# A change to a kernel

A Trainium2 kernel in raw Bass. Each change is traced through the code before it is run; then its result is given, and at the end why.

## The inputs

From the reference program:

~~~python
D_MODEL = 1024
BATCH = 1
SEQ = 1024
DEPTH = 1
HEAD_DIM = 64
DSA_HEADS = 8
IDX_HEADS = 8
IDX_DIM = 64
TOPK_MAX = 256
SWA_HEADS = 8
SWA_KV_HEADS = 2
WINDOW = 128
BLOCK = 128
MEM_TOKENS = 256
MEM_HEADS = 4
MEM_HEAD_DIM = D_MODEL // MEM_HEADS
D_MIX = (DSA_HEADS + SWA_HEADS) * HEAD_DIM
D_FF = 4 * D_MODEL
ROPE_THETA = 10000.0
LN_EPS = 1e-5
DEEPNORM_ALPHA = (2.0 * DEPTH) ** 0.25
DEEPNORM_BETA = (8.0 * DEPTH) ** -0.25
IN_SIZES = (DSA_HEADS * HEAD_DIM, HEAD_DIM, HEAD_DIM,
            IDX_HEADS * IDX_DIM, IDX_DIM, IDX_HEADS,
            SWA_HEADS * HEAD_DIM, SWA_KV_HEADS * HEAD_DIM, SWA_KV_HEADS * HEAD_DIM)
IN_COLS = sum(IN_SIZES)
kernel_name = "hymba_dsa_swa_sink_deepnorm_layer"
_drawn_inputs = setup_inputs
def setup_inputs(seed: int = 0) -> dict:
    key = jax.random.key(seed)
    ks = jax.random.split(key, 20)
    f32 = jnp.float32
    n = lambda k, shape, s: jax.random.normal(k, shape, f32) * s
    x = n(ks[0], (BATCH, SEQ, D_MODEL), 1.0)
    mem = n(ks[1], (BATCH, MEM_TOKENS, D_MODEL), 1.0)
    positions = jnp.broadcast_to(jnp.arange(SEQ, dtype=jnp.int32)[None, :], (BATCH, SEQ))
    return {
        "x": x,
        "mem": mem,
        "positions": positions,
        "w_in": n(ks[2], (DEPTH, D_MODEL, IN_COLS), D_MODEL ** -0.5),
        "b_in": n(ks[3], (DEPTH, IN_COLS), 0.01),
        "swa_sinks": n(ks[4], (DEPTH, SWA_HEADS), 0.5),
        "w_o": n(ks[5], (DEPTH, D_MIX, D_MODEL), D_MIX ** -0.5 * DEEPNORM_BETA),
        "ln1_g": 1.0 + n(ks[6], (DEPTH, D_MODEL), 0.02),
        "ln1_b": n(ks[7], (DEPTH, D_MODEL), 0.02),
        "wq_mem": n(ks[8], (DEPTH, D_MODEL, D_MODEL), D_MODEL ** -0.5),
        "wk_mem": n(ks[9], (DEPTH, D_MODEL, D_MODEL), D_MODEL ** -0.5),
        "wv_mem": n(ks[10], (DEPTH, D_MODEL, D_MODEL), D_MODEL ** -0.5),
        "wo_mem": n(ks[11], (DEPTH, D_MODEL, D_MODEL), D_MODEL ** -0.5 * DEEPNORM_BETA),
        "ln2_g": 1.0 + n(ks[12], (DEPTH, D_MODEL), 0.02),
        "ln2_b": n(ks[13], (DEPTH, D_MODEL), 0.02),
        "w_up": n(ks[14], (DEPTH, D_MODEL, D_FF), D_MODEL ** -0.5 * DEEPNORM_BETA),
        "w_down": n(ks[15], (DEPTH, D_FF, D_MODEL), D_FF ** -0.5 * DEEPNORM_BETA),
        "ln3_g": 1.0 + n(ks[16], (DEPTH, D_MODEL), 0.02),
        "ln3_b": n(ks[17], (DEPTH, D_MODEL), 0.02),
    }
def setup_inputs(seed=0):
    import zlib
    import numpy as np
    out = dict(_drawn_inputs(seed))
    spreads = {}
    factors = {'b_in': 8.0,
     'swa_sinks': 8.0,
     'ln1_g': 2.723,
     'ln1_b': 2.851,
     'ln2_g': 7.972,
     'ln2_b': 7.419,
     'ln3_g': 8.168,
     'ln3_b': 8.213}
    for name, (base, spread) in spreads.items():
        noise = np.random.default_rng([zlib.crc32(name.encode()), seed]).standard_normal(out[name].shape)
        drawn = base * np.exp(spread * noise) if base else spread * noise
        out[name] = __import__('jax').numpy.asarray(drawn.astype(out[name].dtype))
    for name, factor in factors.items():
        out[name] = (out[name] * factor).astype(out[name].dtype)
    return out
~~~

## The kernel

This version passes the check below. Parts that the changes do not touch are left out, as marked.

~~~python
import numpy as np
import concourse.bass as bass
from concourse import mybir
from concourse.alu_op_type import AluOpType as ALU
from contextlib import ExitStack
F32 = mybir.dt.float32
F32R = mybir.dt.float32r
I32 = mybir.dt.int32
U8 = mybir.dt.uint8
U16 = mybir.dt.uint16
BF16 = mybir.dt.bfloat16
ACT = mybir.ActivationFunctionType
AX = mybir.AxisListType
P = 128
SEQ = 1024
D = 1024
FF = 4096
HEAD = 64
HEADS = 8
MEM = 256
MEM_HEADS = 4
MEM_HEAD = D // MEM_HEADS
TOPK = 256
NT = SEQ // P
NK = D // P
HALF = 512
ALPHA = 2.0 ** 0.25
LN_EPS = 1e-5
SCALE = HEAD ** -0.5
# ... lines 30 to 32 left out
FIRST_TOPK_TILE = TOPK // P
V_COLS = HEADS + HEAD + 2 * HEAD
CHUNK = 2048
PIECES = 4
C_V, C_K, C_IQ, C_SQ, C_DQ = 0, 1, 2, 4, 6
C_MEM = 8
# ... lines 39 to 42 left out
N_FF = FF // 256
# ... lines 44 to 56 left out
ROPE = rope_units()
N_HALVES = 2 * len(ROPE)
N_ROPE_INDEX = 2 + 4
N_ROPE_SWA = N_ROPE_INDEX + 4
INDEX_HALF = 2 * N_ROPE_INDEX + 3
BESIDE_HALF = INDEX_HALF + (NT - FIRST_TOPK_TILE)
WIDE_HALF = BESIDE_HALF + 1
# ... lines 64 to 68 left out
    BIAS_COLUMN[("sq", _m)] = 10 + 2 * _m
# ... lines 70 to 89 stand in the diff
T_SWA = 0
# ... lines 91 to 97 left out
N_SEL = NT - FIRST_TOPK_TILE
# ... lines 99 to 112 stand in the diff
    total, at, steps = MEM_HEADS * sum(cost), 0, {}
# ... lines 114 to 122 left out
    last = {}
    for r, (c, _, _) in enumerate(ROPE):
        last[c] = ("A", A_ROPE + 2 * r + 1)
# ... lines 126 to 140 left out
def build_layer(nc, a):
    def place(name, shape, dtype, kb):
        return nc.alloc_sbuf_tensor_at(name, shape, dtype, offset=base + int(kb * 1024))
    base = (nc.sbuf_base + 63) // 64 * 64
    ctx = ExitStack()
    with ctx:
# ... lines 147 to 150 left out
        raw = [place(f"raw{s}", [P, CHUNK], F32, 8 * s) for s in range(2)]
        w_at = [16, 32, 80, 96]
        w_hi = [place(f"w_hi{s}", [P, CHUNK], F32R, w_at[s]) for s in range(4)]
        w_lo = [place(f"w_lo{s}", [P, CHUNK], F32R, w_at[s] + 8) for s in range(4)]
# ... lines 155 to 157 left out
        mem_hi = place("mem_hi", [P, NK, MEM], F32R, 80)
        mem_lo = place("mem_lo", [P, NK, MEM], F32R, 88)
        logit = [place(f"logit{s}", [P, SEQ], F32, 96 + 4 * s) for s in range(2)]
        prob_t = [place(f"prob_t{s}", [P, SEQ], F32, 104 + 4 * s) for s in range(2)]
        band_logit = [place(f"band_logit{s}", [P, PAIR * BAND], F32, 96 + 2 * s) for s in range(4)]
# ... lines 163 to 168 left out
        score, at = {}, 160.0
        for i in range(FIRST_TOPK_TILE, NT):
            score[i] = place(f"score{i}", [P, (i + 1) * P], F32, at)
# ... lines 172 to 178 stand in the diff
        b_v = place("b_v", [P, V_COLS], F32, 120)
# ... lines 180 to 191 left out
        neg_max = place("neg_max", [P, 2 * NT * HEADS], F32, 203)
# ... lines 193 to 195 left out
        count = place("count", [P, N_SEL], F32, 204.0625)
        minus_rank = place("minus_rank", [P, N_SEL], F32, 204.09375)
        sign = place("sign", [P, N_SEL], F32, 204.125)
        trial = place("trial", [P, N_SEL], I32, 204.15625)
        plain = place("plain", [P, N_SEL], I32, 204.1875)
        refused = place("refused", [P, N_SEL], I32, 204.21875)
        negative = place("negative", [P, N_SEL], F32, 204.25)
        threshold = place("threshold", [P, N_SEL], F32, 204.28125)
        ties = place("ties", [P, N_SEL], F32, 204.3125)
        level = place("level", [P, N_SEL], F32, 204.34375)
        offset = place("offset", [P, N_SEL], F32, 204.375)
        unread_wide = [place(f"unread_wide{s}", [P, SEQ], BF16, 60 + 4 * s) for s in range(3)]
        unread = [[place(f"unread{e}_{s}", [P, SEQ], U8, (197, 156)[e] + s) for s in range(2)] for e in range(2)]
        is_tie = unread[1][0]
        tie_rank = place("tie_rank", [P, SEQ], U16, 158)
        p_store = place("p_store", [P, NT, HALF], F32, 176.5)
        gamma = place("gamma", [P, D], F32, 192.5)
        beta = place("beta", [P, D], F32, 196.5)
# ... lines 214 to 218 left out
        ident = place("ident", [P, P], F32, 204.5)
        swa_mask = place("swa_mask", [P, 2 * P], F32, 205.5)
        causal = place("causal", [P, 2 * P], F32, 206.5)
        bias_qk = place("bias_qk", [P, 14], F32, 207.5)
        sinks = place("sinks", [P, HEADS], F32, 207.5625)
# ... lines 224 to 230 stand in the diff
        var_eps = place("var_eps", [P, 1], F32, 205.75)
# ... lines 232 to 239 left out
        banks = ctx.enter_context(nc.psum_tensor("banks", [P, 8 * HALF], F32))
        ring_a = [banks[:, s * HALF:(s + 1) * HALF] for s in range(2)]
        ring_l = [banks[:, (1 + s) * 2 * HALF:(2 + s) * 2 * HALF] for s in range(2)]
# ... lines 243 to 247 left out
        l_full, l_free = sems("l_full", 2), sems("l_free", 2)
        t_full, t_free = sems("t_full", 2), sems("t_free", 2)
        a_full, a_free = sems("a_full", 2), sems("a_free", 2)
# ... lines 251 to 253 left out
        def filled(eng, sem2, n):
            eng.wait_ge(sem2[n % 2], n // 2 + 1)
        def emptied(eng, sem2, n):
            eng.wait_ge(sem2[n % 2], n // 2 + 1)
        def chunk_used(eng, c):
            if c == C_V:
                eng.wait_ge(v_full, NT)
                return
            ring, n = LAST_USE[c]
            filled(eng, a_full if ring == "A" else l_full, n)
        ring_s = [banks[:, (2 + s) * HALF:(3 + s) * HALF] for s in range(3)]
        swa_out = banks[:, 5 * HALF:6 * HALF]
# ... lines 266 to 283 stand in the diff
        v_done = sem("v_done")
# ... lines 285 to 291 left out
        mem_in = sem("mem_in")
        x_in = sems("x_in", NK)
        x_hi_done = sem("x_hi_done")
        x_lo_done = sem("x_lo_done")
        mem_hi_done = sem("mem_hi_done")
        mem_lo_done = sem("mem_lo_done")
        raw_in = sems("raw_in", 2)
# ... lines 299 to 301 left out
        w_ready = sem("w_ready")
# ... lines 303 to 306 left out
        dve_step = sem("dve_step")
        kv_hi_done = sem("kv_hi_done")
        stored = sems("stored", 2)
        prob_done = sem("prob_done")
        pv_done = sem("pv_done")
        trial_ready = sem("trial_ready")
        wide_counted = sem("wide_counted")
# ... lines 314 to 331 left out
        qk_dram = nc.dram_tensor("qk_dram", [2, 14 * P, SEQ], F32, kind="Internal").ap()
# ... lines 333 to 340 stand in the diff
        def slot_of(c):
            return c % 2 if c < C_MIX else (c - C_MIX) % 4
        def columns_of(c):
            return NK * V_COLS if c == C_V else CHUNK
        def source_of(c):
            if c < C_MEM:
                return [a["w_v"], a["w_k"], a["w_iq"][0], a["w_iq"][1], a["w_sq"][0], a["w_sq"][1],
                        a["w_dq"][0], a["w_dq"][1]][c]
            if c < C_MIX:
                h, what = divmod(c - C_MEM, 4)
                return a[("wk_mem", "wv_mem", "wq_mem", "wo_mem")[what]][h]
            if c < C_G:
                return a["w_o"][c - C_MIX]
            if c < C_MLP:
                dram = g_dram if c < C_U else u_dram
                ch, kh = divmod((c - C_G) % 4, 2)
                return dram[4 * kh:4 * kh + 4, :, ch * HALF:(ch + 1) * HALF].rearrange("k p n -> p k n")
            f, what = divmod(c - C_MLP, 2)
            return a[("w_up", "w_down")[what]][f]
        block = ctx.enter_context(nc.Block())
        @block.sync
        def _(sp):
# ... lines 363 to 365 left out
            def load_queries(j):
# ... lines 367 to 373 left out
                for s in range(2):
                    sp.wait_ge(qk_stored[s], 64 * (units // 2))
                if j >= 3:
# ... lines 377 to 386 stand in the diff
                        for m in range(2):
# ... lines 388 to 415 left out
            for name, tile in CONSTS:
                sp.dma_start(tile[:], a[name]).then_inc(consts_in, 16)
            att_loaded = 3
            for c in range(2, N_CHUNKS):
# ... lines 420 to 425 left out
                        load_queries(j)
# ... lines 427 to 435 stand in the diff
                        load_queries(NT - FIRST_TOPK_TILE + att_loaded)
                        att_loaded += 1
                if c == C_MIX + 2:
                    chunk_used(sp, C_MIX - 1)
                    for s in range(2):
                        sp.wait_ge(stored[s], 16 * 4 * MEM_HEADS)
                    attended(sp, 2 * NT - 1)
                    load_gb(0)
                if c == C_U + 1:
                    sp.wait_ge(ln_done, NT)
                    load_gb(1)
                if c == C_MLP + 2:
                    sp.wait_ge(ln_done, 2 * NT)
# ... lines 449 to 460 stand in the diff
            sp.wait_ge(out_done, 16 * NT)
        @block.gpsimd
# ... lines 463 to 469 stand in the diff
                    attended(pool, 2 * NT - 1)
                elif c >= C_MIX + 4:
# ... lines 472 to 483 stand in the diff
            def exact(dst, parts, first=True, final=True):
                for n, (lh, ll, rh, rl) in enumerate(parts):
                    pe.matmul(dst, lh, rh, start=(first and n == 0), stop=False)
                    pe.matmul(dst, lh, rl, start=False, stop=False)
                    last = pe.matmul(dst, ll, rh, start=False, stop=(final and n == len(parts) - 1))
# ... lines 489 to 541 left out
            def memory_product(use):
# ... lines 543 to 565 left out
                else:
# ... lines 567 to 571 left out
                    mm = exact(dst[:], [(kv_hi[1][:, k, row], kv_lo[1][:, k, row], wh[:, k, col], wl[:, k, col])
# ... lines 573 to 592 stand in the diff
                for b in range(PAIR * nk):
                    e, j = divmod(b, nk)
                    mm = pe.transpose(ring_t[m % 2][:, b * P:(b + 1) * P],
# ... lines 596 to 607 stand in the diff
# ... lines 608 to 610 left out
            def scores(d):
# ... lines 612 to 617 left out
# ... lines 618 to 624 stand in the diff
                pe.wait_ge(prob_done, NS + d + 1)
                for g in range((nk + 3) // 4):
                    m = T_DSA[d] + g
                    freed(pe, t_free, m)
                    for j in range(4 * g, min(4 * g + 4, nk)):
                        mm = pe.transpose(ring_t[m % 2][:, (j % 4) * P:(j % 4 + 1) * P],
                                          prob[d % 2][:, j * P:(j + 1) * P], ident[:])
# ... lines 632 to 638 stand in the diff
                    emptied(pe, t_free, T_DSA[d] + g)
# ... lines 640 to 642 left out
                mm.then_inc(a_full[m % 2] if h == HEADS - 1 else pv_done, 1)
# ... lines 644 to 748 left out
        def _(act):
# ... lines 750 to 798 left out
            for r in range(len(ROPE)):
# ... lines 800 to 816 left out
                if wide_bit_beside_rope(2 * r + 1) is not None:
                    count_wide(wide_bit_beside_rope(2 * r + 1), unread_banks)
# ... lines 819 to 825 stand in the diff
# ... lines 826 to 828 left out
                if what < 2:
                    if h:
                        filled(act, a_full, m - 10 + 4)
                    act.activation(kv_hi[what][:], ring_a[m % 2][:], ACT.Copy).then_inc(kv_hi_done, 1)
# ... lines 833 to 836 left out
                act.activation(stage_out[e % 2][:], ring_a[m % 2][:], ACT.Copy).then_inc(a_free[m % 2], 1)
# ... lines 838 to 842 left out
                else:
                    mt, half = divmod(what - 6, 2)
                    dst = u_dram[2 * h + mt, :, half * HALF:(half + 1) * HALF]
# ... lines 846 to 853 stand in the diff
                for e in range(PAIR):
# ... lines 855 to 858 left out
                ex.then_inc(prob_done, 1)
            def swa_move(g):
                if g >= 4:
# ... lines 862 to 868 stand in the diff
                i, h = DSA[d]
                width = (i + 1) * P
# ... lines 871 to 986 left out
        def _(dve):
            steps = [0]
            def chain(ins):
                steps[0] += 1
                ins.then_inc(dve_step, 1)
                dve.wait_ge(dve_step, steps[0])
            def then(ins):
                steps[0] += 1
                ins.then_inc(dve_step, 1)
                return steps[0]
# ... lines 997 to 1096 left out
            def index_sum(n):
# ... lines 1098 to 1101 left out
                if h == 0:
                    dve.tensor_scalar(score[i][:], src, w, None, ALU.mult).then_inc(i_free[n % 3], 1)
                else:
                    indexed(dve, i_free, n - 1)
                    dve.scalar_tensor_tensor(out=score[i][:], in0=src, scalar=w, in1=score[i][:],
                                             op0=ALU.mult, op1=ALU.add).then_inc(i_free[n % 3], 1)
                if h == HEADS - 1:
# ... lines 1109 to 1121 stand in the diff
                        dve.wait_ge(dve_step, written[-2])
                    i = FIRST_TOPK_TILE + c
                    width = (i + 1) * P
                    dst = unread[place_now[0]][len(written) % 2][:, 0:width]
                    written.append(then(dve.tensor_scalar(dst, score[i][:], limit, start, compare, ALU.add,
                                                          accum_out=count[:, c:c + 1])))
                    return 0.19 + width / 937.0
# ... lines 1129 to 1138 left out
                dve.wait_ge(dve_step, last)
                for c in range(N_SEL):
                    i = FIRST_TOPK_TILE + c
                    last = then(dve.tensor_scalar(score[i][:], score[i][:], sign[:, c:c + 1], None, ALU.mult))
                    yield 0.06 + (i + 1) * P / 1700.0, None
# ... lines 1144 to 1203 stand in the diff
                    limit, rank, tie = threshold[:, col], tie_rank[:, 0:width], is_tie[:, 0:width]
                    chain(dve.tensor_scalar(score[i][:], score[i][:], sign[:, col], None, ALU.mult))
                    yield width / 1700.0, None
                    cost = tally(c, ALU.is_gt, limit, None)
                    dve.wait_ge(dve_step, written[-1])
# ... lines 1209 to 1217 left out
                    chain(dve.scalar_tensor_tensor(out=score[i][:], in0=score[i][:], scalar=limit, in1=tie,
                                                   op0=ALU.is_lt, op1=ALU.max))
# ... lines 1220 to 1244 stand in the diff
            def select_for(us):
                while us > 0 and len(selected) < NT:
                    cost, tile = next(selection, (1e9, None))
                    us -= cost
                    if tile is not None:
                        selected.add(tile)
                    if pending:
                        pending.pop(0)()
            def flush():
                while pending:
                    pending.pop(0)()
# ... lines 1256 to 1260 left out
            for v in range(N_HALVES):
# ... lines 1262 to 1272 stand in the diff
                dve.wait_ge(dve_step, steps[0])
                place_now[0] = 1
            def split_memory(use):
                h, kv = divmod(use, 10)
                if kv < 2:
                    m = A_MEM + use
                    dve.wait_ge(kv_hi_done, 2 * h + kv + 1)
# ... lines 1280 to 1310 stand in the diff
                dve.wait_ge(swa_masked, PAIRS * (tile + 1))
                if tile:
                    normalised(dve, tile - 1)
# ... lines 1314 to 1326 stand in the diff
                if tile < NT:
                    dve.wait_ge(sink_done, tile + 1)
                    chain(dve.tensor_tensor(total, total, sink_exp[:], ALU.add))
                chain(dve.reciprocal(inv_sum[:], total))
                attended(dve, tile)
                col = HEADS * HEAD if tile < NT else 0
                dve.tensor_tensor(h_buf[:, tile % NT, col:col + HEADS * HEAD]
                                  .rearrange("p (h d) -> p h d", h=HEADS),
                                  src.rearrange("p (h d) -> p h d", h=HEADS),
# ... lines 1336 to 1348 stand in the diff
                    mask_logits(n - NS)
                if n == MEM_STEP:
                    split_mem()
                for use in products_at(n - 1):
# ... lines 1353 to 1359 stand in the diff
                    dve.wait_ge(hi_done, count + g + 1)
# ... lines 1361 to 1363 left out
            def moments(n, t):
                for half in range(2):
                    c = then(dve.bn_stats(bn[n % 2][:, half, :], h_buf[:, t, half * HALF:(half + 1) * HALF]))
                dve.wait_ge(dve_step, c)
# ... lines 1368 to 1477 left out
# ... lines 1478 to 1484 stand in the diff
            ln2_g, ln2_b, w_up, w_down, ln3_g, ln3_b):
# ... lines 1486 to 1488 left out
    g["mem_t"] = k_tiles(mem[0].T)
    g["positions"] = positions[0]
    at = np.cumsum([0, HEADS * HEAD, HEAD, HEAD, HEADS * HEAD, HEAD, HEADS, HEADS * HEAD, 2 * HEAD, 2 * HEAD])
    w, b = w_in[0], b_in[0]
    names = ("dq", "dk", "dv", "iq", "ik", "iw", "sq", "sk", "sv")
    part = {n: (w[:, at[i]:at[i + 1]], b[at[i]:at[i + 1]]) for i, n in enumerate(names)}
# ... lines 1495 to 1517 left out
    q, k = np.arange(P)[:, None], np.arange(P)[None, :]
# ... lines 1519 to 1525 stand in the diff
# ... lines 1526 to 1538 left out
~~~

## The check

Each version is built for the chip and then run in the instruction-level simulator with its race detector on. The run must end, and the outputs must be finite and agree with the reference within bounds. A version can fail by a data race, a semaphore race, a deadlock, NaN or inf, wrong values, a read of memory that it has not written, or a refusal by the build. The simulator fills memory that was never written with NaN and refuses most reads of bytes that still belong to an earlier tile.

## Change 1, to the kernel above

~~~diff
--- before.py
+++ after.py
@@ -70,20 +70,23 @@
 HEAD_ROW = {"keys": 0, "iq": 2 * P, "D": 6 * P, "S": 10 * P}
 IDX = [(i, h) for i in range(FIRST_TOPK_TILE, NT) for h in range(HEADS)]
 PAIR = 2
-SWA = [(i, h) for i in range(NT) for h in range(0, HEADS, PAIR)]
-NS = len(SWA)
+N_BAND = NT + FIRST_TOPK_TILE
+BAND_HEADS = [(t, h) for t in range(N_BAND) for h in range(0, HEADS, PAIR)]
+NS = len(BAND_HEADS)
 PAIRS = HEADS // PAIR
-DSA = [(i, h) for i in range(NT) for h in range(HEADS)]
+DSA = [(i, h) for i in range(FIRST_TOPK_TILE, NT) for h in range(HEADS)]
 ND = len(DSA)
 BAND = 2 * P
-def band_of(i):
-    return (i - 1, 2) if i else (0, 1)
+def keys_of(t):
+    if t >= NT:
+        return 0, t - NT + 1
+    return (t - 1, 2) if t else (0, 1)
 def tile_at(n):
-    return n // PAIRS if n < NS else NT + (n - NS) // HEADS
+    return n // PAIRS if n < NS else N_BAND + (n - NS) // HEADS
 A_ROPE = 0
 A_MEM = A_ROPE + N_HALVES
 A_ATT = A_MEM + 10 * MEM_HEADS
-A_UP = A_ATT + NT
+A_UP = A_ATT + NT - FIRST_TOPK_TILE
 L_ATT = 0
 L_GEMM = L_ATT + ND
 L_DOWN = L_GEMM + 3 * 2 * NT
@@ -99,14 +102,15 @@
 WIDE = N_SEL - 3
 TOP_BIT = 30
 SIGN_BIT = -(1 << 31)
+WIDE_END = N_HALVES - 2
 def wide_bit_beside_rope(v):
-    return TOP_BIT - (v - WIDE_HALF) if WIDE_HALF <= v < N_HALVES else None
+    return TOP_BIT - (v - WIDE_HALF) if WIDE_HALF <= v < WIDE_END else None
 def wide_bit_counted(n):
-    done = N_HALVES - WIDE_HALF
-    j = 2 * (n + 1) // 3
-    return TOP_BIT - done - j if n >= 0 and 3 * j // 2 == n and j <= TOP_BIT - done else None
+    done = WIDE_END - WIDE_HALF
+    j = (4 * n + 6) // 7
+    return TOP_BIT - done - j if n >= 0 and 7 * j // 4 == n and j <= TOP_BIT - done else None
 MEM_STEP = 2
-BUDGET_SWA = 1.5
+BUDGET_BAND, BUDGET_DSA = 1.8, 2.0
 FIRST_PRODUCT = 3
 def product_steps():
     cost = [48, 48] + 4 * [12] + 4 * [12]
@@ -172,7 +176,6 @@
             at += (i + 1) * P * 4 / 1024
         x_raw = [place(f"x_raw{k}", [P, SEQ], F32, (128 if k < 4 else 160) + 4 * (k % 4))
                  for k in range(NK)]
-        mem_raw = place("mem_raw", [P, NK, MEM], F32, 72)
         pos_i = place("pos_i", [P, SEQ], I32, 144)
         angle = place("angle", [P, SEQ], F32, 112)
         turns = place("turns", [P, SEQ], F32, 116)
@@ -224,7 +227,6 @@
         neg_sinks = place("neg_sinks", [P, HEADS], F32, 207.59375)
         inv_freq = place("inv_freq", [P, 1], F32, 207.625)
         eps = place("eps", [P, 1], F32, 207.65625)
-        bits = place("bits", [P, TOP_BIT], I32, 207.6875)
         bn = [place(f"bn{s}", [P, 2, 6], F32, 205.5 + s / 16) for s in range(2)]
         mean_var = [place(f"mean_var{s}", [P, 2], F32, 205.625 + s / 32) for s in range(2)]
         std = [place(f"std{s}", [P, 1], F32, 205.6875 + s / 32) for s in range(2)]
@@ -266,18 +268,18 @@
         def indexed(eng, sem3, n):
             eng.wait_ge(sem3[n % 3], n // 3 + 1)
         def attended(eng, tile):
-            if tile < NT:
+            if tile < N_BAND:
                 eng.wait_ge(swa_multiplied, PAIRS * (tile + 1))
             else:
-                filled(eng, a_full, A_ATT + tile - NT)
+                filled(eng, a_full, A_ATT + tile - N_BAND)
         def normalised(eng, tile):
-            if tile < NT:
+            if tile < N_BAND:
                 eng.wait_ge(swa_free, tile + 1)
             else:
-                emptied(eng, a_free, A_ATT + tile - NT)
+                emptied(eng, a_free, A_ATT + tile - N_BAND)
         def multiplied(eng, d):
             if d % HEADS == HEADS - 1:
-                attended(eng, NT + d // HEADS)
+                attended(eng, N_BAND + d // HEADS)
             else:
                 eng.wait_ge(pv_done, d // HEADS * (HEADS - 1) + d % HEADS + 1)
         v_full = sem("v_full")
@@ -333,8 +335,12 @@
         g_dram = nc.dram_tensor("g_dram", [NK, P, D], F32, kind="Internal").ap()
         u_dram = nc.dram_tensor("u_dram", [NK, P, D], F32, kind="Internal").ap()
         CONSTS = [("ident", ident), ("swa_mask", swa_mask), ("causal", causal),
-                  ("bias_qk", bias_qk), ("bits", bits)]
+                  ("bias_qk", bias_qk)]
         N_CONSTS = len(CONSTS) + 2
+        def raw_of(c):
+            return c if c < C_MEM else c + 1
+        def mem_raw(slot_view=raw[C_MEM % 2]):
+            return slot_view[:].rearrange("p (k m) -> p k m", k=NK)
         def v_piece(p):
             n = NK * V_COLS // PIECES
             return slice(p * n, (p + 1) * n)
@@ -377,10 +383,10 @@
                     before = j - 3 - (NT - FIRST_TOPK_TILE)
                     if before < 0:
                         indexed(sp, i_full, (j - 2) * HEADS - 1)
-                    elif before < NT:
+                    elif before < N_BAND:
                         sp.wait_ge(swa_scored, PAIRS * (before + 1))
                     else:
-                        filled(sp, l_full, L_ATT + (before - NT) * HEADS + HEADS - 1)
+                        filled(sp, l_full, L_ATT + (before - N_BAND) * HEADS + HEADS - 1)
                 for part in range(2):
                     for half in range(2):
                         d0 = part * HEAD + half * ROT
@@ -427,9 +433,9 @@
                 if c == C_MEM:
                     for j in range(3):
                         load_queries(NT - FIRST_TOPK_TILE + j)
-                if c == C_MEM + 2:
-                    chunk_used(sp, C_MEM - 1)
-                    sp.dma_start(mem_raw[:], a["mem_t"]).then_inc(mem_in, 16)
+                if c == C_MEM:
+                    sp.wait_ge(w_ready, PIECES * (c - 2))
+                    sp.dma_start(mem_raw(), a["mem_t"]).then_inc(mem_in, 16)
                 if C_MEM + 2 < c <= C_MIX + 2:
                     ahead = 2 * NT if c == C_MIX + 2 else 3 + tile_at(mem_unit(c - 3) - 1)
                     while att_loaded < ahead:
@@ -449,12 +455,14 @@
                     load_gb(2)
                 if c == 2:
                     sp.wait_ge(v_w_ready, PIECES)
+                elif c == C_MEM + 1:
+                    sp.wait_ge(mem_lo_done, 1)
                 else:
-                    sp.wait_ge(w_ready, PIECES * (c - 2))
-                dst = raw[c % 2][:, 0:columns_of(c)]
+                    sp.wait_ge(w_ready, PIECES * (c - 2 + (c == C_MEM)))
+                dst = raw[raw_of(c) % 2][:, 0:columns_of(c)]
                 if C_G <= c < C_MLP:
                     dst = dst.rearrange("p (k n) -> p k n", k=4)
-                sp.dma_start(dst, source_of(c)).then_inc(raw_in[c % 2], 16)
+                sp.dma_start(dst, source_of(c)).then_inc(raw_in[raw_of(c) % 2], 16)
             for t in range(NT):
                 sp.wait_ge(ln_done, 2 * NT + t + 1)
                 sp.dma_start(a["out"][t], h_buf[:, t, :]).then_inc(out_done, 16)
@@ -463,7 +471,9 @@
         def _(pool):
             for c in range(1, N_CHUNKS):
                 s, n = slot_of(c), columns_of(c)
-                pool.wait_ge(raw_in[c % 2], 16 * (c // 2 + 1))
+                r = raw_of(c)
+                landed = r // 2 + 1 - (r > C_MEM and r % 2 == C_MEM % 2)
+                pool.wait_ge(raw_in[r % 2], 16 * landed)
                 if 2 <= c < C_MIX + 2:
                     chunk_used(pool, c - 2)
                 elif C_MIX + 2 <= c < C_MIX + 4:
@@ -472,12 +482,12 @@
                     chunk_used(pool, c - 4)
                 for p in range(PIECES):
                     col = slice(p * n // PIECES, (p + 1) * n // PIECES)
-                    pool.tensor_scalar(w_hi[s][:, col], raw[c % 2][:, col], 1.0, 1.0, ALU.mult, ALU.mult)\
+                    pool.tensor_scalar(w_hi[s][:, col], raw[r % 2][:, col], 1.0, 1.0, ALU.mult, ALU.mult)\
                         .then_inc(w_rounded, 1)
                 for p in range(PIECES):
                     col = slice(p * n // PIECES, (p + 1) * n // PIECES)
                     pool.wait_ge(w_rounded, PIECES * (c - 1) + p + 1)
-                    pool.tensor_tensor(w_lo[s][:, col], raw[c % 2][:, col], w_hi[s][:, col].bitcast(F32),
+                    pool.tensor_tensor(w_lo[s][:, col], raw[r % 2][:, col], w_hi[s][:, col].bitcast(F32),
                                        ALU.subtract).then_inc(w_ready, 1)
         @block.tensor
         def _(pe):
@@ -573,20 +583,21 @@
                                         for k in range(2)])
                 mm.then_inc(a_full[m % 2], 1)
             def swa_scores(g):
-                i, h = SWA[g]
-                k0, nk = band_of(i)
-                j = NT - FIRST_TOPK_TILE + i
+                t, h = BAND_HEADS[g]
+                k0, nk = keys_of(t)
+                key = 2 + h // (HEADS // 2) if t < NT else 0
+                j = NT - FIRST_TOPK_TILE + t
                 pe.wait_ge(q_in[j % 3], 128 * (j // 3 + 1))
                 if g == 0:
-                    pe.wait_ge(wide_counted, (N_HALVES - WIDE_HALF) * (N_SEL - WIDE))
+                    pe.wait_ge(wide_counted, (WIDE_END - WIDE_HALF) * (N_SEL - WIDE))
                 if g >= 3:
                     pe.wait_ge(swa_masked, g - 2)
                 for e in range(PAIR):
                     mm = split_scores(ring_s[g % 3][:, e * BAND:(e + 1) * BAND], q_tile[j % 3][:, h + e, :],
-                                      2 + h // (HEADS // 2), k0 * P, nk * P)
+                                      key, k0 * P, nk * P)
                 mm.then_inc(swa_scored, 1)
             def swa_turn(g):
-                nk = band_of(SWA[g][0])[1]
+                nk = keys_of(BAND_HEADS[g][0])[1]
                 pe.wait_ge(prob_done, g + 1)
                 m = T_SWA + g
                 freed(pe, t_free, m)
@@ -596,12 +607,12 @@
                                       band_prob[g % 4][:, e * BAND + j * P:e * BAND + (j + 1) * P], ident[:])
                 mm.then_inc(t_full[m % 2], 1)
             def swa_values(g):
-                i, h = SWA[g]
-                k0, nk = band_of(i)
-                if h == 0 and i:
-                    normalised(pe, i - 1)
+                t, h = BAND_HEADS[g]
+                k0, nk = keys_of(t)
+                if h == 0 and t:
+                    normalised(pe, t - 1)
                 emptied(pe, t_free, T_SWA + g)
-                v0 = HEADS + HEAD + HEAD * (h // (HEADS // 2))
+                v0 = HEADS + HEAD + HEAD * (h // (HEADS // 2)) if t < NT else HEADS
                 for b in range(PAIR * nk):
                     e, j = divmod(b, nk)
                     mm = pe.matmul(swa_out[:, (h + e) * HEAD:(h + e + 1) * HEAD],
@@ -618,7 +629,7 @@
                 if d == 0:
                     pe.wait_ge(swa_masked, NS)
                 if nk * P > HALF:
-                    normalised(pe, NT - 1)
+                    normalised(pe, N_BAND - 1)
                 split_scores(ring_l[m % 2], q_tile[j % 3][:, h, :], 0, 0, nk * P).then_inc(l_full[m % 2], 1)
             def turn_probs(d):
                 nk = DSA[d][0] + 1
@@ -632,7 +643,7 @@
                     mm.then_inc(t_full[m % 2], 1)
             def times_values(d):
                 i, h = DSA[d]
-                m = A_ATT + i
+                m = A_ATT + i - FIRST_TOPK_TILE
                 if h == 0:
                     freed(pe, a_free, m)
                 for g in range((i + 4) // 4):
@@ -819,7 +830,8 @@
             act.wait_ge(rope_done, N_HALVES)
             def round_mem():
                 act.wait_ge(mem_in, 16)
-                act.activation(mem_hi[:], mem_raw[:], ACT.Copy).then_inc(mem_hi_done, 1)
+                chunk_used(act, C_MEM - 1)
+                act.activation(mem_hi[:], mem_raw(), ACT.Copy).then_inc(mem_hi_done, 1)
                 for s in range(2):
                     act.wait_ge(qk_stored[s], 32 * len(ROPE))
             def move_memory(use):
@@ -846,8 +858,8 @@
                     src = stage_out[e % 2][:]
                 act.dma_start(dst, src).then_inc(stored[e % 2], 16)
             def swa_exp(g):
-                i, h = SWA[g]
-                width = band_of(i)[1] * P
+                i, h = BAND_HEADS[g]
+                width = keys_of(i)[1] * P
                 act.wait_ge(swa_masked, g + 1)
                 if g >= 4:
                     filled(act, t_full, T_SWA + g - 4)
@@ -862,7 +874,7 @@
                     act.wait_ge(swa_multiplied, g - 3)
                 m = T_SWA + g
                 filled(act, t_full, m)
-                w = PAIR * band_of(SWA[g][0])[1] * P
+                w = PAIR * keys_of(BAND_HEADS[g][0])[1] * P
                 act.activation(band_prob_t[g % 4][:, 0:w], ring_t[m % 2][:, 0:w], ACT.Copy)\
                     .then_inc(t_free[m % 2], 1)
             def exp_unit(d):
@@ -1109,13 +1121,16 @@
                     indexed(dve, i_free, n)
                     own = slice(i * P, width)
                     chain(dve.tensor_tensor(score[i][:, own], score[i][:, own], causal[:, P:2 * P], ALU.add))
-            def set_next(cols, k):
+            def find_refused(c, k, limit):
+                return dve.tensor_scalar(refused[:, c:c + 1], count[:, c:c + 1], limit, float(1 << k),
+                                         ALU.is_lt, ALU.mult)
+            def set_next(c, k):
+                col = slice(c, c + 1)
                 if k == 0:
-                    return dve.tensor_tensor(trial[:, cols], refused[:, cols], trial[:, cols], ALU.bitwise_xor)
-                return dve.scalar_tensor_tensor(out=trial[:, cols], in0=refused[:, cols], scalar=bits[:, k - 1:k],
-                                                in1=trial[:, cols], op0=ALU.bitwise_xor, op1=ALU.bitwise_xor)
+                    return dve.tensor_scalar(trial[:, col], refused[:, col], trial[:, col], None, ALU.bitwise_xor)
+                return dve.tensor_scalar(trial[:, col], refused[:, col], trial[:, col], 1 << (k - 1),
+                                         ALU.bitwise_xor, ALU.bitwise_xor)
             def select_keys():
-                groups = [(0, WIDE - 1), (WIDE - 1, WIDE)]
                 written = []
                 def tally(c, compare, limit, start):
                     if len(written) >= 2:
@@ -1144,60 +1159,46 @@
                 dve.wait_ge(dve_step, last)
                 narrow, wide = slice(0, WIDE), slice(WIDE, N_SEL)
                 for c in range(WIDE, N_SEL):
-                    then(dve.tensor_scalar(offset[:, c:c + 1], minus_rank[:, c:c + 1], 2.0,
-                                           float((FIRST_TOPK_TILE + c + 1) * P), ALU.mult, ALU.add))
+                    then(dve.tensor_scalar(offset[:, c:c + 1], minus_rank[:, c:c + 1], -2.0,
+                                           -float((FIRST_TOPK_TILE + c + 1) * P), ALU.mult, ALU.add))
                 top = TOP_BIT
                 then(dve.memset(trial[:, narrow], 1 << top))
                 dve.wait_ge(dve_step, steps[0])
                 dve.memset(trial[:, wide], SIGN_BIT + (1 << top)).then_inc(trial_ready, 1)
-                small = []
-                def take_back(g, k):
-                    lo, hi = groups[g]
-                    counted = written[-1]
-                    def find():
-                        dve.wait_ge(dve_step, counted)
-                        found[g] = then(dve.tensor_scalar(refused[:, lo:hi], count[:, lo:hi], 0.0,
-                                                          float(1 << k), ALU.is_lt, ALU.mult))
-                    def apply():
-                        dve.wait_ge(dve_step, found[g])
-                        ready[g] = then(set_next(slice(lo, hi), k))
-                    return [find, apply]
-                found, ready = [0, 0], [steps[0], steps[0]]
-                for k in range(top, -1, -1):
-                    for g, (lo, hi) in enumerate(groups):
-                        dve.wait_ge(dve_step, ready[g])
-                        for n, c in enumerate(range(lo, hi)):
-                            cost = tally(c, ALU.is_ge, trial[:, c:c + 1].bitcast(F32), minus_rank[:, c:c + 1])
-                            yield cost, None
-                            if small:
-                                small.pop(0)()
-                            if n == hi - lo - 1:
-                                for step in small:
-                                    step()
-                        small = take_back(g, k)
-                for step in small:
-                    step()
-                dve.wait_ge(dve_step, steps[0])
-                chain(dve.tensor_tensor(threshold[:, narrow], sign[:, narrow], trial[:, narrow].bitcast(F32),
-                                        ALU.mult))
-                for c in range(N_SEL):
-                    while c == WIDE and not wide_set[0]:
-                        yield 1e9, None
-                    if c == WIDE:
-                        dve.wait_ge(trial_ready, TOP_BIT + 2)
-                        found = plain[:, wide]
-                        chain(dve.tensor_scalar(found, trial[:, wide], SIGN_BIT, None, ALU.bitwise_xor))
-                        found = found.bitcast(F32)
-                        chain(dve.scalar_tensor_tensor(out=level[:, wide], in0=found, scalar=1.25 * 2.0 ** -24,
-                                                       in1=found, op0=ALU.mult, op1=ALU.add))
-                        for cc in range(WIDE, N_SEL):
-                            yield tally(cc, ALU.is_ge, level[:, cc:cc + 1], minus_rank[:, cc:cc + 1]), None
-                        dve.wait_ge(dve_step, written[-1])
-                        chain(dve.tensor_tensor(level[:, wide], level[:, wide], found, ALU.subtract))
-                        chain(dve.scalar_tensor_tensor(out=level[:, wide], in0=count[:, wide], scalar=0.0,
-                                                       in1=level[:, wide], op0=ALU.is_ge, op1=ALU.mult))
-                        chain(dve.tensor_tensor(level[:, wide], level[:, wide], found, ALU.add))
-                        chain(dve.tensor_tensor(threshold[:, wide], sign[:, wide], level[:, wide], ALU.mult))
+                set_at = {c: steps[0] for c in range(WIDE)}
+                def narrow_tally(c):
+                    dve.wait_ge(dve_step, set_at[c])
+                    return tally(c, ALU.is_ge, trial[:, c:c + 1].bitcast(F32), minus_rank[:, c:c + 1]), written[-1]
+                def narrow_set(c, k, counted):
+                    dve.wait_ge(dve_step, counted)
+                    dve.wait_ge(dve_step, then(find_refused(c, k, 0.0)))
+                    set_at[c] = then(set_next(c, k))
+                def bisect(cols):
+                    waiting = None
+                    for k in range(top, -1, -1):
+                        for c in cols:
+                            cost, counted = narrow_tally(c)
+                            if waiting is not None:
+                                narrow_set(*waiting)
+                            waiting = (c, k, counted)
+                            yield cost + 0.3, None
+                    narrow_set(*waiting)
+                def bisect_alone(c, beside):
+                    for k in range(top, -1, -1):
+                        cost, counted = narrow_tally(c)
+                        yield cost + 0.3, None
+                        more = next(beside, None)
+                        if more is not None:
+                            yield more
+                        narrow_set(c, k, counted)
+                    yield from beside
+                def finish_narrow(cols):
+                    for c in cols:
+                        dve.wait_ge(dve_step, set_at[c])
+                        chain(dve.tensor_tensor(threshold[:, c:c + 1], sign[:, c:c + 1],
+                                                trial[:, c:c + 1].bitcast(F32), ALU.mult))
+                        yield from finish(c)
+                def finish(c):
                     i = FIRST_TOPK_TILE + c
                     width = (i + 1) * P
                     col = slice(c, c + 1)
@@ -1220,25 +1221,43 @@
                     yield width / 900.0, None
                     chain(dve.tensor_scalar(score[i][:], score[i][:], MASKED, None, ALU.mult))
                     yield width / 1700.0, i
+                yield from bisect((0, 1))
+                yield from bisect_alone(2, finish_narrow((0, 1)))
+                yield from finish_narrow((2,))
+                while not wide_set[0]:
+                    yield 1e9, None
+                dve.wait_ge(trial_ready, TOP_BIT + 2)
+                found = plain[:, wide]
+                chain(dve.tensor_scalar(found, trial[:, wide], SIGN_BIT, None, ALU.bitwise_xor))
+                found = found.bitcast(F32)
+                chain(dve.scalar_tensor_tensor(out=level[:, wide], in0=found, scalar=1.25 * 2.0 ** -24,
+                                               in1=found, op0=ALU.mult, op1=ALU.add))
+                for c in range(WIDE, N_SEL):
+                    yield tally(c, ALU.is_ge, level[:, c:c + 1], minus_rank[:, c:c + 1]), None
+                dve.wait_ge(dve_step, written[-1])
+                chain(dve.tensor_tensor(level[:, wide], level[:, wide], found, ALU.subtract))
+                chain(dve.scalar_tensor_tensor(out=level[:, wide], in0=count[:, wide], scalar=0.0,
+                                               in1=level[:, wide], op0=ALU.is_ge, op1=ALU.mult))
+                chain(dve.tensor_tensor(level[:, wide], level[:, wide], found, ALU.add))
+                chain(dve.tensor_tensor(threshold[:, wide], sign[:, wide], level[:, wide], ALU.mult))
+                for c in range(WIDE, N_SEL):
+                    yield from finish(c)
             pending = []
             wide_set = [False]
             def set_wide(k):
-                wide = slice(WIDE, N_SEL)
                 at = {}
-                def weigh():
+                def find():
                     dve.wait_ge(wide_counted, (TOP_BIT - k + 1) * (N_SEL - WIDE))
-                    at["level"] = then(dve.tensor_tensor(level[:, wide], count[:, wide], offset[:, wide],
-                                                         ALU.add))
-                def find():
-                    dve.wait_ge(dve_step, at["level"])
-                    at["found"] = then(dve.tensor_scalar(refused[:, wide], level[:, wide], 0.0,
-                                                         float(1 << k), ALU.is_lt, ALU.mult))
+                    for c in range(WIDE, N_SEL):
+                        at[c] = then(find_refused(c, k, offset[:, c:c + 1]))
                 def apply():
-                    dve.wait_ge(dve_step, at["found"])
-                    set_next(wide, k).then_inc(trial_ready, 1)
+                    for c in range(WIDE, N_SEL):
+                        dve.wait_ge(dve_step, at[c])
+                        ins = set_next(c, k)
+                    ins.then_inc(trial_ready, 1)
                     if k == 0:
                         wide_set[0] = True
-                return [weigh, find, apply]
+                return [find, apply]
             place_now = [0]
             selection = select_keys()
             selected = set(range(FIRST_TOPK_TILE))
@@ -1262,11 +1281,9 @@
                 rotate_and_split(v)
                 if BESIDE_HALF <= v < N_HALVES - 1:
                     select_for(9.0 if v < WIDE_HALF else 2.0)
-            pending.extend(set_wide(wide_bit_beside_rope(N_HALVES - 1)))
-            flush()
             def split_mem():
                 dve.wait_ge(mem_hi_done, 1)
-                dve.tensor_tensor(mem_lo[:], mem_raw[:], mem_hi[:].bitcast(F32), ALU.subtract)\
+                dve.tensor_tensor(mem_lo[:], mem_raw(), mem_hi[:].bitcast(F32), ALU.subtract)\
                     .then_inc(mem_lo_done, 1)
                 for s in range(2):
                     dve.wait_ge(qk_stored[s], 32 * len(ROPE))
@@ -1280,31 +1297,31 @@
                     dve.tensor_tensor(kv_lo[kv][:], ring_a[m % 2][:], kv_hi[kv][:].bitcast(F32),
                                       ALU.subtract).then_inc(a_free[m % 2], 1)
             def swa_mask_logits(g):
-                i, h = SWA[g]
-                width = band_of(i)[1] * P
+                i, h = BAND_HEADS[g]
+                width = keys_of(i)[1] * P
+                mask = (swa_mask if i < NT else causal)[:, BAND - width:]
                 dve.wait_ge(swa_scored, g + 1)
                 if g >= 4:
                     dve.wait_ge(prob_done, g - 3)
                 for e in range(PAIR):
                     col = slice(i * HEADS + h + e, i * HEADS + h + e + 1)
                     part = slice(e * BAND, e * BAND + width)
-                    ins = dve.tensor_tensor_reduce(band_logit[g % 4][:, part], ring_s[g % 3][:, part],
-                                                   swa_mask[:, BAND - width:], -SCALE, neg_sinks[:, h + e:h + e + 1],
-                                                   ALU.add, ALU.min, neg_max[:, col])
+                    start = neg_sinks[:, h + e:h + e + 1] if i < NT else 3.0e38
+                    ins = dve.tensor_tensor_reduce(band_logit[g % 4][:, part], ring_s[g % 3][:, part], mask,
+                                                   -SCALE, start, ALU.add, ALU.min, neg_max[:, col])
                 ins.then_inc(swa_masked, 1)
             def mask_logits(d):
                 i, h = DSA[d]
                 select_until(i)
                 width = (i + 1) * P
                 col = slice((NT + i) * HEADS + h, (NT + i) * HEADS + h + 1)
-                mask = causal[:, 2 * P - width:] if i < FIRST_TOPK_TILE else score[i][:]
                 m = L_ATT + d
                 filled(dve, l_full, m)
                 if d >= 2:
                     dve.wait_ge(prob_done, NS + d - 1)
                 else:
                     dve.wait_ge(prob_done, NS - 2 + 2 * d)
-                dve.tensor_tensor_reduce(logit[d % 2][:, 0:width], ring_l[m % 2][:, 0:width], mask,
+                dve.tensor_tensor_reduce(logit[d % 2][:, 0:width], ring_l[m % 2][:, 0:width], score[i][:],
                                          -SCALE, 3.0e38, ALU.add, ALU.min, neg_max[:, col])\
                     .then_inc(l_free[m % 2], 1)
             def add_sinks(tile):
@@ -1314,13 +1331,13 @@
                 dve.tensor_tensor(sink_exp[:], neg_max[:, tile * HEADS:(tile + 1) * HEADS], sinks[:],
                                   ALU.add).then_inc(sink_sum, 1)
             def normalise(tile):
-                if tile < NT:
+                if tile < N_BAND:
                     src, free = swa_out, swa_free
                     dve.wait_ge(prob_done, PAIRS * (tile + 1))
                 else:
-                    m = A_ATT + tile - NT
+                    m = A_ATT + tile - N_BAND
                     src, free = ring_a[m % 2][:], a_free[m % 2]
-                    dve.wait_ge(prob_done, NS + (tile - NT + 1) * HEADS)
+                    dve.wait_ge(prob_done, NS + (tile - N_BAND + 1) * HEADS)
                 total = sums[:, tile * HEADS:(tile + 1) * HEADS]
                 if tile:
                     normalised(dve, tile - 1)
@@ -1336,13 +1353,13 @@
                                   inv_sum[:].rearrange("p (h o) -> p h o", o=1)
                                   .to_broadcast([P, HEADS, HEAD]), ALU.mult).then_inc(free, 1)
             for n in range(NS + ND + 4):
-                if n >= 2 * PAIRS and n % PAIRS == 0 and n // PAIRS <= NT + 1:
+                if n >= 2 * PAIRS and n % PAIRS == 0 and n // PAIRS <= N_BAND + 1:
                     normalise(n // PAIRS - 2)
                 if n >= PAIRS and n % PAIRS == 0 and n // PAIRS <= NT:
                     add_sinks(n // PAIRS - 1)
                 last = n - 4 - NS
                 if last >= 0 and last % HEADS == HEADS - 1:
-                    normalise(NT + last // HEADS)
+                    normalise(N_BAND + last // HEADS)
                 if n < NS:
                     swa_mask_logits(n)
                 elif n < NS + ND:
@@ -1353,7 +1370,7 @@
                     split_memory(use)
                 if wide_bit_counted(n - 1) is not None:
                     pending.extend(set_wide(wide_bit_counted(n - 1)))
-                select_for(BUDGET_SWA if n < NS else 1.3)
+                select_for(BUDGET_BAND if n < NS else BUDGET_DSA)
                 flush()
             def low_groups(n, t, count):
                 for g in range(2):
@@ -1478,7 +1495,7 @@
             norm(3 * NT - 1, NT - 1)
 INPUTS = ("x", "x_t", "mem_t", "positions", "w_v", "w_k", "w_iq", "w_dq", "w_sq", "bias_qk", "bias_v", "sinks",
           "wk_mem", "wv_mem", "wq_mem", "wo_mem", "w_o", "w_up", "w_down", "gamma", "beta",
-          "ident", "swa_mask", "causal", "inv_freq", "bits")
+          "ident", "swa_mask", "causal", "inv_freq")
 def k_tiles(w):
     return np.ascontiguousarray(w.reshape(-1, P, w.shape[1]).transpose(1, 0, 2))
 def lay_out(x, mem, positions, w_in, b_in, swa_sinks, w_o, ln1_g, ln1_b, wq_mem, wk_mem, wv_mem, wo_mem,
@@ -1519,7 +1536,6 @@
     own = np.where(k <= q, 0.0, MASKED)
     g["swa_mask"] = np.concatenate([np.where(k > q, 0.0, MASKED), own], axis=1).astype(np.float32)
     g["causal"] = np.concatenate([np.zeros((P, P)), own], axis=1).astype(np.float32)
-    g["bits"] = np.tile(1 << np.arange(TOP_BIT, dtype=np.int32), (P, 1))
     inv = (10000.0 ** (-np.arange(0, HEAD, 2, dtype=np.float64) / HEAD)).astype(np.float32)
     g["inv_freq"] = np.tile(inv, P // (HEAD // 2)).reshape(P, 1)
     return {n: np.ascontiguousarray(g[n]) for n in INPUTS}
~~~

### Trace

1. Hunks in order, without judgement.
- Tables: `BAND_HEADS` has 10 tiles x 4 pairs, so NS = 40. DSA covers i = 2..7, so ND = 48. `keys_of`, `tile_at` and `A_UP` follow. `WIDE_END`, `wide_bit_counted` and the budgets change.
- `mem_raw` leaves 72 KiB and becomes a view of raw[0]. `bits` is removed.
- `attended`, `normalised` and `multiplied` use N_BAND.
- `raw_of` is added. The SP loads, the Pool waits and the raw slots follow it.
- PE band scores and values gain a DSA case (key 0, v0 = HEADS). The A unit is renumbered.
- ACT: `round_mem` gains `chunk_used`. The band widths follow `keys_of`.
- DVE: `find_refused`/`set_next` work on one column, and `offset` changes sign. The generators `bisect`, `bisect_alone`, `finish_narrow` and `finish` are new, `set_wide` is shortened, and the flush after rope is removed.
- DVE masks and `normalise` take the band tiles. Host `bits` is gone.

2. Does the raw ring still match its semaphores? Chunk c increments w_ready to 4c. The mem load waits for 24, so chunk 6 has left raw[0]. Chunk 8 has r = 9, slot 1, and waits for 28, so chunk 7 is consumed. Chunk 9 has r = 10, slot 0, and waits for mem_lo_done. The DVE subtract that raises it follows mem_hi_done, so both readers are finished. Chunk 10 has r = 11 and waits for 32. Pool for r = 9 waits for 16*5 on raw_in[1], its fifth load. For r = 10, `landed` = 6-1 = 5 on raw_in[0], which saw r = 0,2,4,6,10. The counts agree.

3. Can SP at chunk 9 wait for ever? `split_mem` runs at DVE n = 2, after mask units 0..2, which need only query tile 6. That tile is loaded at c = 8, before SP blocks, and the products start at step 3. No cycle appears. `mem_hi` formerly followed the chunk 7 use through SP's wait. ACT now has `chunk_used(act, C_MEM - 1)` itself.

4. Band tiles 8 and 9: `keys_of(8)` = (0,1) and `keys_of(9)` = (0,2). The masks are `causal[:, 128:]` and `causal[:, 0:]`, which are the own block and zeros plus the own block. j = 6+8 and 6+9 match the old numbering of DSA tiles 0 and 1. neg_max columns 64..79 belong to tiles 8 and 9. DSA i = 2 uses (8+2)*8 = 80, and `normalise` tile 10 reads sums from 80. `tile % NT` gives 0, 1, 2..7. The last `normalise` is 10+5 = 15. `normalise(9)` runs at n = 44, before the first score wider than one bank (i = 4, d = 16) is masked at n = 56.

5. Wide bits: N_HALVES = 28 by row count (14 units), WIDE_HALF = 22 and WIDE_END = 26, so bits 30..27 run beside rope. `swa_scores(0)` waits for 4*3 = 12. For the rest, n = 0 gives j = 0 (bit 26), n = 1 gives j = 1, n = 2 none, n = 3 gives j = 2, and n = 45 gives (186)//7 = 26 with 182//4 = 45, bit 0. DVE sets it at n = 46, and tile i = 5 is first needed at n = 40+24 = 64. trial_ready reaches 1+31 = 32 = TOP_BIT+2. The place where rope extends `pending` is left out. Should the list still be pending then, the budget of 2.0 at v = 26 permits at least two pops, enough for its two items.

6. Offset: the old test was count + 2*minus_rank + width < 0. The new test is count < -2*minus_rank - width, which is the same test with exact small numbers. In `apply` only the last of three writes increments trial_ready. VectorE is strict FIFO, and the loop that keeps only `last` relies on the same completion.

7. `set_next` takes an int32 pointer scalar and an int immediate, both under xor. The Trainium skill's "DVE: scalar operands, raw-bit mode" says a 4-byte pointer scalar and an immediate both reach the lane as raw bits in this mode. `trial[:, c]` was written under `set_at[c]`, which `narrow_tally` awaits. This is legal as far as the printed lines show.

8. `bisect((0, 1))`: tally c0; tally c1 then set c0; wait set_at[0], tally c0 then set c1. count[:, c] is read by `find_refused` and awaited before the next tally of c. The last `narrow_set` closes bit 0 of column 1. The values hold.

9. `bisect_alone(2, finish_narrow((0, 1)))` interleaves two bodies, at each yield of the second. Which scratch do they share? `tally` writes `unread[place_now[0]][len(written) % 2][:, 0:width]`. Once `place_now[0] = 1`, slot 0 is KiB 156. `finish` holds its tie mask in `is_tie = unread[1][0]`, the same KiB 156. The old code finished a column only after every narrow bisection, and its own tally preceded the making of `tie`.

10. Is place 1 in force by then? `bisect` makes 62 yields of about 0.9 to 1.0. Rope gives 9 + 5*2 = 19, roughly 28 yields, 16 of them from `bisect`, and the remaining 46 need about 23 steps at 1.8. The switch comes with `split_mem` at n = 2. So yes.

11. Run it: the k = 30 tally of column 2, then `finish(0)` multiplies by sign and yields. The k = 29 tally, then `finish(0)` tallies and goes on into lines 1209 to 1217, left out. They must produce rank and tie, which the printed `in1=tie` at the end consumes. The other whole-tile operations each have a priced yield after them (`width / 1700.0`, `width / 900.0`), and `cost` still has to be yielded there. If a yield stands between making tie, ranking and the `ALU.max`, a column 2 tally enters. Successive tallies alternate slots, so two such yields put one in slot 0 whatever the starting parity.

12. That tally writes 640 bytes (width of i = 4) over the 384 tie bytes of tile 2. The bytes become `score >= trial` for other rows of keys. `chain` and the written waits order everything on VectorE, so no race arises, and the bytes are written and finite. `(score < limit) max tie` then masks wrongly chosen keys, and `finish(1)` repeats it on 512 bytes. Could `while us > 0` or `select_until` avoid it? Neither changes the generator's order.

13. Weighing: the raw ring, waits, band tiles and wide bits close. The remaining fault is the tie mask sharing bytes with the interleaved tally. The exact yields are unseen, so it is likely rather than proved. Met first would be wrongly selected keys for query tiles 2 and 3, with finite wrong outputs.

Verdict before the run: it gives wrong values (chance of passing: 39 in 100).

### Result

The version failed with a data race.

~~~text
RaceCondition: Single-core race (core 0)
READ(unread1_0_149) without proper synchronization with prior op WRITE(unread1_0_149) which is DVE instruction #669, but this READ is only synchronized with DVE instructions through #668.
Prior Instruction I-13622 : DVE TensorScalarPtr wait:S[dve_step]>=327 out=[dt.uint8@unread1_0_149_set:[[1024, 128], [1, 640]], dt.float32@count_133_set+2:[[6, 128], [1, 1]]] in=[dt.float32@score4_93_set:[[640, 128], [1, 640]], dt.float32@trial_136_set+2:[[6, 128], [1, 1]], dt.float32@minus_rank_134_set+2:[[6, 128], [1, 1]]] op0=AluOpType.is_ge reverse0=False op1=AluOpType.add reverse1=False apply_transpose=False is_tensor_scalar_addr=False is_scalar_tensor_tensor=False is_tensor_tensor_scan=False negate_second_output=False  update:S[dve_step]++1
Current Instruction I-13629 : DVE TensorScalarPtr out=[dt.uint16@tie_rank_151_set:[[1024, 128], [1, 384]]] in=[dt.uint8@unread1_0_149_set:[[1024, 128], [1, 384]], 0, dt.uint8@unread1_0_149_set:[[1024, 128], [1, 384]]] op0=AluOpType.add reverse0=False op1=AluOpType.bypass reverse1=False apply_transpose=False is_tensor_scalar_addr=False is_scalar_tensor_tensor=True is_tensor_tensor_scan=True negate_second_output=False  update:S[dve_step]++1
~~~

## Trying a fix

Steps 9 to 12 found the sharing, though step 12 ruled out a race: tally #669 writes 640 `unread1_0` bytes for `score4`, and the 384-wide `tie_rank` scan reads them unwaited. Columns 0 and 1 need separate mask bytes. `tie_rank`'s second KiB is spare then; waiting alone would leave corruption.

~~~diff
--- before.py
+++ after.py
@@ -212,4 +212,5 @@
         is_tie = unread[1][0]
         tie_rank = place("tie_rank", [P, SEQ], U16, 158)
+        early_tie = place("early_tie", [P, HALF], U8, 159)
         p_store = place("p_store", [P, NT, HALF], F32, 176.5)
         gamma = place("gamma", [P, D], F32, 192.5)
@@ -1203,5 +1204,6 @@
                     width = (i + 1) * P
                     col = slice(c, c + 1)
-                    limit, rank, tie = threshold[:, col], tie_rank[:, 0:width], is_tie[:, 0:width]
+                    limit, rank = threshold[:, col], tie_rank[:, 0:width]
+                    tie = (early_tie if c < 2 else is_tie)[:, 0:width]
                     chain(dve.tensor_scalar(score[i][:], score[i][:], sign[:, col], None, ALU.mult))
                     yield width / 1700.0, None
~~~

Columns 0 and 1 have widths 384 and 512, so their uint16 ranks end at or before 159 KiB, where the new mask starts; it ends at 159.5. The interleaved tallies stay within 156 to 158. Later columns keep `is_tie`, with no tally between. The risks are an unseen user of those bytes, a left-out line naming `is_tie` directly, or a later fault in the DSA schedule; passing is still the more likely end. Chance of passing: 75 in 100.

The patched version passed the check.

The run confirms that separate mask bytes clear the reported race and that the outputs agree; the patched version was not run on a chip. This cures the fault: the column 2 tally can no longer replace the tie flags, and neither the interleaving nor any wait changes. Nothing of the change is given up. Columns 2 to 5 need no mending, since no other column's tally enters their `finish`.

## Why change 1 failed

On VectorE, a read of bytes that an earlier instruction wrote needs a wait that covers that writer, or an explicit drain. The message applies this rule, and the Trainium skill's VectorE page agrees that the DRAIN after every op does not make such a read safe. A chip would be harmed even in strict order, because the tally has replaced the tie flags. Before the change each column was finished inline, after the narrow bisection, so no other tally came between making the mask and using it.

The trace in hindsight. Steps 9 to 11 reached the shared bytes and the interleaving, and hold. Step 12 went wrong at "`chain` and the written waits order everything on VectorE, so no race arises": it did not list which wait covers the foreign tally.

The printed code shows none. `tally` waits only for `written[-2]`. The `dve.wait_ge(dve_step, written[-1])` in `finish` stands before the tie mask is used. `narrow_set(c, k, counted)`, which does wait for the tally, runs only after `next(beside, None)` has issued the scan.

The race is reported before any output is compared, so step 13's "Met first would be wrongly selected keys" falls too. The wrong values of step 12 are still what a chip would likely give (not run).

To carry over. When two generators on one engine are interleaved, list the scratch that each holds across a yield. The other generator must not write those bytes while their contents are still needed; a wait would not bring them back. Where one instruction is meant to read what another wrote, name the wait that orders the write before the read, since queue order alone is not such a wait.
